# A change to a kernel

A Trainium2 kernel in raw Bass. Each change is traced through the code before it is run; then its result is given, and at the end why.

## The inputs

From the reference program:

~~~python
D_MODEL = 1024
BATCH = 1
SEQ = 256
DEPTH = 1
CHUNK = 64
SSM_INNER = 1024
SSM_HEAD_DIM = 64
SSM_HEADS = SSM_INNER // SSM_HEAD_DIM
SSM_GROUPS = 2
SSM_STATE = 128
SSM_CONV = 4
SSM_CONV_DIM = SSM_INNER + 2 * SSM_GROUPS * SSM_STATE
LRU_WIDTH = 1024
LRU_BLOCKS = 16
LRU_BLOCK = LRU_WIDTH // LRU_BLOCKS
LRU_CONV = 4
LRU_C = 8.0
FFN_DIM = 3072
FFN_CONV = 3
N_BRANCHES = 2
RMS_EPS = 1e-6
IN_SPLITS = (
    SSM_INNER,
    SSM_INNER + SSM_CONV_DIM,
    SSM_INNER + SSM_CONV_DIM + SSM_HEADS,
    SSM_INNER + SSM_CONV_DIM + SSM_HEADS + LRU_WIDTH,
    SSM_INNER + SSM_CONV_DIM + SSM_HEADS + 2 * LRU_WIDTH,
)
N_IN = SSM_INNER + SSM_CONV_DIM + SSM_HEADS + 2 * LRU_WIDTH + N_BRANCHES * D_MODEL
N_BRANCH = 4
BRANCH_W = D_MODEL // 2
DN_HEADS = 4
DN_DK = BRANCH_W // DN_HEADS
DN_DV = BRANCH_W // DN_HEADS
DN_CHUNK = 64
CONV_W = 4
GM_GROUPS = 4
GM_CH = BRANCH_W // GM_GROUPS
GM_CHUNK = 128
SW_HEADS = 8
SW_KV_HEADS = 2
SW_HD = BRANCH_W // SW_HEADS
def setup_inputs(seed=0):
    out = dict(first_inputs(seed))
    for name, value in second_inputs(seed + 1).items():
        if name != "x":
            out[name + "_2"] = value
    return out
def setup_inputs(seed=0):
    import zlib
    import numpy as np
    out = dict(_drawn_inputs(seed))
    spreads = {}
    factors = {'lru_br': 27.634,
     'lru_bi': 8.0,
     'gate_b': 7.344,
     'ffn_conv_b': 2.719,
     'norm_mem_2': 8.0,
     'gm_norm_2': 15.675,
     'sinks_2': 42.408,
     'a_log_2': 4.158,
     'dt_bias_2': 3.186,
     'dn_norm_2': 8.0,
     'spatial_b_2': 8.0}
    for name, (base, spread) in spreads.items():
        noise = np.random.default_rng([zlib.crc32(name.encode()), seed]).standard_normal(out[name].shape)
        drawn = base * np.exp(spread * noise) if base else spread * noise
        out[name] = __import__('jax').numpy.asarray(drawn.astype(out[name].dtype))
    for name, factor in factors.items():
        out[name] = (out[name] * factor).astype(out[name].dtype)
    return out
~~~

## The kernel

This version passes the check below. Parts that the changes do not touch are left out, as marked.

~~~python
from contextlib import ExitStack
import numpy as np
import concourse.bass as bass
from concourse import mybir
F = mybir.dt.float32
R = mybir.dt.float32r
BF = mybir.dt.bfloat16
I32 = mybir.dt.int32
ALU = mybir.AluOpType
ACT = mybir.ActivationFunctionType
AX = mybir.AxisListType
MUL, ADD, SUB, MAX, MIN = ALU.mult, ALU.add, ALU.subtract, ALU.max, ALU.min
P = 128
T = 256
D = 1024
# ... lines 16 to 132 left out
class Tally:
    def __init__(self, sem):
        self.sem, self.n, self.at = sem, 0, {}
    def now(self, *event):
        self.n += 1
        self.at[event] = self.n
        return self.sem, 1
    def of(self, *event):
        return self.sem, self.at.get(event, 1) if Tally.counting else self.at[event]
    def also(self, *event):
        self.at[event] = self.n
# ... lines 144 to 155 left out
FIRST, LAST = {}, {}
for _q, (_c, _u) in enumerate(UNITS):
    FIRST.setdefault(STREAM[_c][0], _q)
    LAST[STREAM[_c][0]] = _q
# ... lines 160 to 162 left out
class Walk:
    def __init__(self, split):
        self.split, self.q, self.split_to, self.t, self.lanes = split, 0, 0, 0, []
    def unit(self, ahead=NS - 1):
        q = self.q
        self.q += 1
        self.ahead(min(q + ahead, NU - 1))
        return q
    def ahead(self, q):
        while self.split_to <= q:
            if self.split_to != SPARE:
                self.split(self.split_to)
            self.split_to += 1
# ... lines 176 to 187 left out
    def until(self, t):
        while self.t < t:
            yield
    def cols(self, name, together=False, mid=None):
        assert FIRST[name] == self.q, (name, self.q)
        n = LAST[name] - FIRST[name] + 1
        for j in range(n):
            self.unit(NS - 1 - j if together else NS - 1)
            if mid is not None and j < n - 1:
                mid()
            if not together:
                self.tick()
# ... lines 200 to 245 left out
    before, had = {}, {}
    for name, b in bank.items():
        before[name] = had.get(b)
# ... lines 249 to 253 left out
T_HEAD = 25
# ... lines 255 to 262 left out
TURN_BANK = {"fpre": [7, 0, 3, 4]}
TILE_BANK = [[3, 0], [4, 5]]
DN_SEQ = [("kt0", "D"), ("kt1", "D"), ("nq", "D"), ("vt0", "D"), ("vt1", "D"), ("kk0", "D"), ("kk1", "D"), ("tl", "A")]
# ... lines 266 to 273 stand in the diff
    return 3 + (DN_AT[name] + 1) % 3
def build_program(nc, first, gates, ws, par, con, masks, bd, rows, swt, xin, xtok, min_, post, decay, gates2, out):
    ctx = ExitStack()
    with ctx:
# ... lines 278 to 301 left out
        BR = sb("br", [P, 2, 2048], R)
        def ar(kb, *shape):
            n = 1
            for k in shape:
                n *= k
            v = ARENA[:, kb * 256:kb * 256 + n]
            if len(shape) == 2:
                return v.rearrange("p (a b) -> p a b", a=shape[0])
            if len(shape) == 3:
                return v.rearrange("p (a b c) -> p a b c", a=shape[0], b=shape[1])
            return v
# ... lines 313 to 322 left out
        SM = sb("sm", [P, 394])
        NW = SM[:, 304:352].rearrange("p (a b) -> p a b", a=3)
# ... lines 325 to 328 left out
        INCL, SAME, INCS = cn("incl"), cn("same"), cn("incs")
# ... lines 330 to 346 left out
        BGC, BGF = ar(78, 8, 128).rearrange("p g (f e) -> p g f e", f=2), ar(82, 4, T)
# ... lines 348 to 353 left out
        YBh, YBl = (BR[:, i, :].rearrange("p (k t) -> p k t", k=8) for i in range(2))
# ... lines 355 to 367 left out
        SWPT = (PW[:, 384:768], ar(60, 384))
        XQ = ar(19, 4, T)
        GU, GV = ar(23, 2, 512), ar(27, 2, 512)
# ... lines 371 to 376 stand in the diff
        swtT, GROW = ar(46, 4, 128), ar(44, 512)
        DL, DLT = (bdT[:, 8 * i:8 * i + 4, :].rearrange("p k e -> p (k e)").rearrange("p (f h e) -> p f h e", f=2, h=4)
                   for i in range(2))
        WC = [ar(kb, 2, 4, 64) for kb in (4, 8, 78, 82, 86)]
        U, S = ar(4, 2, 4, 128), ar(78, 4, 128)
# ... lines 382 to 387 left out
        VSUM = SM[:, 280:282]
        lam = SM[:, 0:40].rearrange("p (a b) -> p a b", a=5)
        sp2 = SM[:, 40:48]
        hbr, hbi, hgb = SM[:, 48:56], SM[:, 56:64], SM[:, 64:80]
        aneg, nsp4, an2 = SM[:, 256:272], SM[:, 88:96], SM[:, 80:84]
        cols_dt = SM[:, 96:160].rearrange("p (a b) -> p a b", a=4)
# ... lines 394 to 403 left out
        DLAST = SM[:, 256:272].rearrange("p (h c) -> p h c", h=4)
# ... lines 405 to 411 left out
        def heads(bank):
            return PB[bank][:, :].rearrange("p (h e) -> p h e", h=4)
# ... lines 414 to 424 left out
        hi, lo, unit = tally("split_hi"), tally("split_lo"), tally("unit")
        a_xw, d_xw = tally("xw_hi"), tally("xw_lo")
        a_sq, d_add, p_norm, d_rs = tally("norm_square"), tally("norm_add"), tally("norm_sum"), tally("norm_rsqrt")
# ... lines 428 to 433 left out
        g_dn = tally("dn_pool")
# ... lines 435 to 442 left out
        p_dn, a_dn, d_dn = tally("dn_pe"), tally("dn_act"), tally("dn_dve")
# ... lines 444 to 545 left out
        def pe_program(e):
            walk = Walk(lambda q: None)
            def mm(o, l, r, st=True, sp=True):
                return e.matmul(o, l, r, start=st, stop=sp, skip_group_check=True)
# ... lines 550 to 560 left out
            def chunk(name, xh, xl, beside=()):
                b, n = BANK[name], LAST[name] - FIRST[name] + 1
                for j in range(n):
                    q = walk.unit()
                    wh, wl = weights(q, 8)
                    high_ready(q)
                    if j == 0:
                        bank_free(name)
                    if j == 1 and name == "mk1":
                        low_ready(q)
                        for k in range(8):
                            if (j, k) in beside:
                                beside[j, k]()
                            mm(half(b, j), wh[:, k, :], xh[:, k, :], k == 0, False)
                            mm(half(b, j), wh[:, k, :], xl[:, k, :], False, False)
                            m = mm(half(b, j), wl[:, k, :], xh[:, k, :], False, k == 7)
                            if k == 4:
                                walk.mid()
                        m.then_inc(*unit.now(q))
                        walk.tick()
                        continue
                    for k in range(8):
                        if (j, k) in beside:
                            beside[j, k]()
                        if k == 6:
                            walk.mid()
                        mm(half(b, j), wh[:, k, :], xh[:, k, :], k == 0, False)
                        mm(half(b, j), wh[:, k, :], xl[:, k, :], False, False)
                    low_ready(q)
                    for k in range(8):
                        m = mm(half(b, j), wl[:, k, :], xh[:, k, :], False, k == 7)
                    m.then_inc(*unit.now(q))
                    walk.tick()
# ... lines 594 to 720 left out
            def mix_sums():
                e.wait_ge(s_con, 16)
                e.wait_ge(*d_add.of("mix", 3))
                column_sums(7, 0, [SC0[:, 0, :]], True, True).then_inc(*p_norm.now("mix", "sum"))
# ... lines 725 to 727 left out
            def norm_sums_last(tag, bank, sq):
                e.wait_ge(*a_sq.of(tag, 3))
# ... lines 730 to 733 left out
            def norm_spread(tag, bank):
                e.wait_ge(*d_rs.of(tag))
                spread(bank, 0, 0, True).then_inc(*p_norm.now(tag, "row"))
            def ssd_lane():
# ... lines 738 to 752 left out
                for g in range(2):
# ... lines 754 to 756 left out
                    e.wait_ge(*(d_ssd.of("cb", 0) if g else d_ev.of("xbc0")))
# ... lines 758 to 767 left out
                def y_pair(t):
                    yb = 5 + t % 2
                    e.wait_ge(*d_ssd.of("dec", 2 * t + 1))
                    if t >= 2:
                        e.wait_ge(*d_ssd.of("y", t - 2))
                    elif t == 0:
                        e.wait_ge(*d_cv.of("xbc3"))
                    else:
                        e.wait_ge(*d_dt.of("cols"))
                    for q in (2 * t, 2 * t + 1):
                        o, dq = PB[yb][64 * (q % 2):64 * (q % 2) + 64, :], DEC[q % 8]
# ... lines 779 to 787 stand in the diff
                    m = column_sums(3, 2 * g, [SSQ[:, 4 * g, :]], g == 0, g == 1)
                m.then_inc(*p_ssd.now("gsum"))
                yield from walk.until(55)
                e.wait_ge(*d_rs.of("ssd"))
# ... lines 792 to 808 left out
            def rows_lane():
# ... lines 810 to 817 left out
                mm(PB[6][:, 24:32], SAME[:, :], SM[:, 152:160]).then_inc(*p_rw.now("gc"))
# ... lines 819 to 824 left out
            def dn_lane():
                q_, k_, v_ = QKV[:, 0:4, :], QKV[:, 4:8, :], QKV[:, 8:12, :]
                CHUNK = [slice(0, 64), slice(64, 128)]
                def bank(name):
                    n = DN_AT[name]
                    if n >= 3:
                        e.wait_ge(*dn_emptied(DN_SEQ[n - 3][0]))
                    return PB[dn_bank(name)]
                def prods(name, l, r):
                    ps = bank(name)
# ... lines 835 to 838 left out
                    m.then_inc(*p_dn.now(name))
                def turn64(name, l):
                    ps, i64 = bank(name), cn("ident64", 64)
# ... lines 842 to 846 left out
                def by_value(name, f, l, r):
                    ps = bank(name)
                    for h in range(4):
                        for r_ in CHUNK:
                            m = mm(ps[r_, 128 * h:128 * h + 128], l[r_, f, h, :], r[r_, f, h, :])
                    m.then_inc(*p_dn.now(name))
                def turn(name, tiles):
                    ps = bank(name)
                    for h, t in enumerate(tiles):
                        m = tr(ps[:, 128 * h:128 * h + 128], t)
                    m.then_inc(*p_dn.now(name))
# ... lines 858 to 862 left out
                e.wait_ge(*a_dn.of("sq"))
                for h in range(4):
                    m = column_sums(dn_bank("nq"), 2 * h, [QSQ[:, h, :]], h == 0, h == 3)
                m.then_inc(*p_dn.now("nq"))
# ... lines 867 to 870 left out
                for p in range(2):
                    yield from walk.until(171 + 3 * p)
                    ps = bank(f"kk{p}")
# ... lines 874 to 879 left out
                    m.then_inc(*p_dn.now(f"kk{p}"))
# ... lines 881 to 883 left out
                Q = WC[4]
                for level, d, dT, d2, d2T in dn_levels():
# ... lines 886 to 889 left out
                    else:
                        e.wait_ge(*a_dn.of(f"sq{level - 1}t"))
                        e.wait_ge(*(d_dn.of("q0") if level == 1 else d_dn.of("inv0")))
                        prods(f"inv{level - 1}", d, Q)
# ... lines 894 to 897 left out
                e.wait_ge(*a_dn.of("sq2n"))
                e.wait_ge(*d_dn.of("inv1"))
                prods("inv2", WC[2], Q)
                for n, name in enumerate((32, 64)):
# ... lines 902 to 904 left out
                    turn64(f"qt{name}", Q)
                    e.wait_ge(*d_dn.of("c", name))
                    prods(f"cq{name}", C, Q)
                    yield from walk.until((191, 194)[n])
                    e.wait_ge(*a_dn.of(f"cq{name}"))
# ... lines 910 to 930 stand in the diff
                        for h in range(4):
# ... lines 932 to 945 stand in the diff
                for i in range(2):
                    if i:
                        yield
# ... lines 949 to 1051 left out
            def normed_low(tag):
                return lambda k: e.wait_ge(*(g_hl if k % 2 and tag == "mix" else d_hl).of(tag, k))
# ... lines 1054 to 1058 left out
            for i in range(4):
# ... lines 1060 to 1062 left out
                for k in (2 * i, 2 * i + 1):
                    e.wait_ge(*d_xw.of(k))
                    mm(PB[6][0:32, 0:T], DTS[:, k, :], YBh[:, k, :], k == 0, False)
                    m = mm(PB[6][0:16, 0:T], DTS[:, k, 0:16], YBl[:, k, :], False, k == 7)
                if i == 3:
                    m.then_inc(*p_dt.now("dt"))
                cs = [(half(BANK["xbc4"], c), slice(128 * c, 128 * c + 128)) for c in range(2)]
                e.wait_ge(*(hi.of(q) if i % 2 else hi.of(q, "first")))
                for k in (2 * i, 2 * i + 1):
                    for o, w in cs:
                        mm(o, wh[:, k % 4, w], YBh[:, k, :], k == 0 and w.start == 0, False)
                        mm(o, wh[:, k % 4, w], YBl[:, k, :], False, False)
                e.wait_ge(*(lo.of(q) if i % 2 else lo.of(q, "first")))
                for k in (2 * i, 2 * i + 1):
                    for o, w in cs:
                        m = mm(o, wl[:, k % 4, w], YBh[:, k, :], False, k == 7)
# ... lines 1079 to 1085 stand in the diff
            for i in range(1, 4):
                chunk(f"g{i}", Hh, Hl)
                chunk(f"xbc{i}", Hh, Hl)
            for i in range(4):
                chunk(f"lx{i}", Hh, Hl)
                chunk(f"z{i}", Hh, Hl)
            for i in range(4):
                chunk(f"ly{i}", Hh, Hl)
            for i in range(4, 8):
                chunk(f"g{i}", Hh, Hl)
# ... lines 1096 to 1099 left out
            for i in range(4):
                chunk(f"pl{i}", YBh, YBl, {(0, 2 * q): hidden(q) for q in range(4)} if i == 0 else ())
# ... lines 1102 to 1110 left out
            for _ in out_project(["wo0_0", "wo1_0", "wo0_1", "wo1_1"], "mixpost", YBh, YBl, lambda i: e.wait_ge(*d_mg.of(i)), 4):
# ... lines 1112 to 1243 left out
        def act_program(e):
# ... lines 1245 to 1255 left out
            def act(o, i, f, bias=0.0, scale=1.0):
                return e.activation(o, i, f, bias=bias, scale=scale)
# ... lines 1258 to 1277 left out
            def root(tag, kind, tt):
# ... lines 1279 to 1396 left out
            def lru_lane():
# ... lines 1398 to 1424 left out
                for q in range(4):
# ... lines 1426 to 1428 left out
                    act(YBh[:, sl, :], XC[:, sl, :], ACT.Copy).then_inc(*a_yb.now(q))
                yield
            def rows_lane():
# ... lines 1432 to 1434 left out
                act(r16, PB[6][0:16, 0:T], ACT.Copy).then_inc(*a_rw.now("raw"))
# ... lines 1436 to 1447 left out
                act(r12, PB[6][0:12, 32:288], ACT.Copy).then_inc(*a_rw.now("rows"))
                yield
            def dn_lane():
# ... lines 1451 to 1454 left out
                def empty(name, o):
                    e.wait_ge(*p_dn.of(name))
                    act(o, compact(dn_bank(name)), ACT.Copy).then_inc(*a_dn.now(name))
                yield from walk.until(161)
                e.wait_ge(*a_silu.of("dnq1"))
                act(QSQ, QKV[:, 0:4, :], ACT.Square).then_inc(*a_dn.now("sq"))
                yield from walk.until(162)
                for hf in range(2):
                    e.wait_ge(*p_dn.of(f"kt{hf}"))
                    head_squares(heads(dn_bank(f"kt{hf}")), VB, KSUM, hf, a_dn.now("ksq", hf))
                for p in range(2):
                    yield from walk.until(170 + 2 * p)
                    e.wait_ge(*g_dn.of("seg", p))
                    act(ET[:, :, 2 * p:2 * p + 2, :], ET[:, :, 2 * p:2 * p + 2, :], ACT.Exp).then_inc(*a_dn.now("dec", p))
# ... lines 1469 to 1474 left out
                        empty(f"sq{level}t", d2T)
                for n, name in enumerate((32, 64)):
                    yield from walk.until((189, 192)[n])
# ... lines 1478 to 1498 stand in the diff
                        head_squares(OTK[:, c - 2, :, :], KT, OSUM, c - 2, a_dn.now("osq", c - 2))
                yield
            def softmax_exp(ex, ps, spans, which, scale, done):
                mx, nm, sm_, es = soft_stats(which)
                for i, (a_, b_) in enumerate(spans):
                    m = e.activation(ex[:, a_:b_], ps[:, a_:b_], ACT.Exp, bias=nm[:, i:i + 1], scale=scale, accum_out=sm_[:, i:i + 1])
                m.then_inc(*done)
            def gm_xm_lane():
# ... lines 1507 to 1510 left out
                for h in range(4):
# ... lines 1512 to 1520 left out
                    act(PX[:, 512:1024], PB[7][:, :], ACT.Copy).then_inc(*a_xm.now("pt", h))
                for gp in range(2):
                    yield from walk.until(196 + 2 * gp)
                    e.wait_ge(*p_gm.of("t", gp))
                    act(BRB[1][0][:, 2 * gp:2 * gp + 2, :], two(7), ACT.Copy).then_inc(*a_br.now(1, gp))
                yield
            def sw_lane():
                mx, nm, sm_, es = soft_stats(1)
                for n, (i, a_) in enumerate(SW_ORDER):
# ... lines 1530 to 1535 left out
                    act(SWPT[a_], PB[6][:, 0:384], ACT.Copy).then_inc(*a_sw.now("pt", i, a_))
# ... lines 1537 to 1539 left out
            act(SM[:, 392:393], SM[:, 392:393], ACT.Sqrt)
            e.wait_ge(s_first, 16)
            act(DTS[:, :, 0:16], DTX, ACT.Copy).then_inc(*a_dt.now("w"))
            for i in range(4):
                e.wait_ge(s_x[i], 16)
                for k in (2 * i, 2 * i + 1):
# ... lines 1546 to 1560 stand in the diff
            h_parts("mix", SC1)
            walk.unit()
            walk.tick()
            def gates(i):
# ... lines 1565 to 1574 left out
            def xbc_first(i):
                name = f"xbc{i}"
                if name in RAW_CHUNKS:
                    e.wait_ge(*d_ev.of(name))
                    src = [RAWX[RAW_CHUNKS[name]][:, j, :] for j in range(2)]
                else:
# ... lines 1581 to 1588 stand in the diff
                gates(i)
                xbc_first(i - 1)
                walk.cols(f"xbc{i}")
# ... lines 1592 to 1601 left out
            for i in range(4):
                walk.cols(f"ly{i}")
                chunk_done(f"ly{i}")
                act(LY[:, 2 * i:2 * i + 2, :], two(BANK[f"ly{i}"]), ACT.Copy).then_inc(*a_ev.now(f"ly{i}"))
# ... lines 1606 to 1609 left out
            for i in range(4):
                walk.cols(f"pl{i}")
                if i == 2:
                    for k in range(8):
                        e.wait_ge(*d_ssd.of("ya", k))
                        act(Hh[:, k, :], XBC[:, k, :], ACT.Copy).then_inc(*a_ya.now(k))
            e.wait_ge(s_mem, 16)
            e.wait_ge(*d_yb.of(3))
            for i in range(4):
                act(MEMQ[:, 2 * i:2 * i + 2, :], MEMF[:, 2 * i:2 * i + 2, :], ACT.Square).then_inc(*a_sq.now("mem", i))
            for i in range(4):
                walk.cols(f"ps{i}")
                e.wait_ge(*d_ev.of("sum", f"ps{i}"))
                act(YBh[:, 2 * i:2 * i + 2, :], MG[:, 2 * i:2 * i + 2, :], ACT.Copy, scale=0.5).then_inc(*a_mg.now(i))
# ... lines 1624 to 1626 left out
            for q in range(4):
# ... lines 1628 to 1631 left out
                act(Hh[:, sl, :], MEMF[:, sl, :], ACT.Copy).then_inc(*a_mh.now(1, q))
# ... lines 1633 to 1637 left out
            for j in range(24):
                name = f"fu{j}"
                walk.cols(name, j == 0)
                e.wait_ge(*(d_ev.of(name) if name in APART else unit.of(LAST[name])))
# ... lines 1642 to 1767 left out
        def dve_program(e):
# ... lines 1769 to 1777 left out
            def tt(o, a, b, op):
                return e.tensor_tensor(o, a, b, op)
            tt_ = tt
            def ts(o, a, s1, op0, s2=None, op1=None):
                if op1 is None:
                    return e.tensor_scalar(o, a, s1, None, op0)
                return e.tensor_scalar(o, a, s1, s2, op0, op1)
# ... lines 1785 to 1968 left out
            def ffn_lane():
# ... lines 1970 to 1978 left out
                tt(YBl[:, 7, :], FF[:, 1, :], YBh[:, 7, :].bitcast(F), SUB).then_inc(*d_fp.now("low"))
                yield
            def ssd_lane():
                yield from walk.until(4)
                e.wait_ge(*p_dt.of("raw"))
                e.wait_ge(*d_rs.of("mix"))
# ... lines 1985 to 1991 left out
                stt(adt, dtc, -1.0, aneg.unsqueeze(1).to_broadcast([P, 2, 16]), MUL, MUL).then_inc(*d_dt.now("adt"))
# ... lines 1993 to 1995 left out
                ts(cols_dt[:, 2:4, :], PB[6][:, 32:64].rearrange("p (a b) -> p a b", a=2), -1.0, MUL).then_inc(*d_dt.now("cols"))
# ... lines 1997 to 2005 left out
                for (q, hf), t in T_XDT.items():
                    yield from walk.until(t)
                    e.wait_ge(*p_ssd.of("xt", q, hf))
                    tt(XDT[:, hf, 8 * q:8 * q + 8, :], PB[3][:, :].rearrange("p (h e) -> p h e", h=8),
                       cols_dt[:, hf, 8 * q:8 * q + 8].unsqueeze(2).to_broadcast([P, 8, 64]), MUL).then_inc(*d_ssd.now("xdt", q, hf))
                def skip(t):
                    e.wait_ge(*p_ssd.of("y", t))
                    stt(XBC[:, t, :], XBC[:, t, :], pc("dskip", t), PB[5 + t % 2][:, 0:T], MUL, ADD).then_inc(*d_ssd.now("y", t))
                def seg(h):
# ... lines 2015 to 2018 left out
                    for i, sl in enumerate((slice(0, T), slice(T, 384))):
                        m = ts(DEC[h % 8][:, sl], ACS[:, h, 128 * i:T], cols_dt[:, 2 + i, h:h + 1], ADD, 0.0, MIN)
                    m.then_inc(*d_ssd.now("seg", h))
                yield from walk.until(T_HEAD - 1)
                seg(0)
                for h in range(16):
# ... lines 2025 to 2038 stand in the diff
                    sl = slice(2 * t, 2 * t + 2)
                    e.wait_ge(*d_ssd.of("y", 2 * t + 1))
                    e.wait_ge(*d_ev.of(f"z{t}"))
# ... lines 2042 to 2050 left out
                rsqrt("ssd", NW, 3, 4, 512, p_ssd.of("gsum"))
# ... lines 2052 to 2058 left out
            def lru_lane():
                yield from walk.until(19)
                ts(lam[:, 0, :], pc("lam", 0, 8), -1.0, MUL).then_inc(*d_lru.now("nlam"))
                e.wait_ge(*d_lru.last())
                yield from softplus(d_lru, 19, lam[:, 0, :], lam[:, 4, :], [lam[:, i, :] for i in (1, 2, 3)], a_lru.of("exp"))
                ts(sp2, lam[:, 4, :], 2.0, MUL).then_inc(*d_lru.now("sp2"))
                ts(nsp4, lam[:, 4, :], -4.0, MUL).then_inc(*d_lru.now("nsp4"))
# ... lines 2066 to 2087 left out
                for q in range(4):
# ... lines 2089 to 2091 left out
                    tt(YBl[:, sl, :], XC[:, sl, :], YBh[:, sl, :].bitcast(F), SUB).then_inc(*d_yb.now(q))
# ... lines 2093 to 2115 left out
            def dn_lane():
                v_of = dn_bank
                MASKS = {n: cn(n, 64).unsqueeze(1).unsqueeze(1).to_broadcast([P, 2, 4, 64])
                         for n in ("up16", "low16", "b32", "b64", "ident64")}
                Q = WC[4]
                def update(name, op):
                    e.wait_ge(*p_dn.of(name))
                    tt(Q, Q, compact(v_of(name)), op).then_inc(*d_dn.now(name))
# ... lines 2124 to 2126 left out
                ts(HDNN, pc("dnn"), 0.5, MUL).then_inc(*d_dn.now("hdnn"))
                e.wait_ge(*d_rw.of("bge"))
                for hf in range(2):
                    e.wait_ge(*a_dn.of("ksq", hf))
                    by_token(KBE[:, hf, :, :], heads(v_of(f"kt{hf}")), bge[:, hf, :]).then_inc(*d_dn.now("kbe", hf))
                yield from walk.until(163)
                e.wait_ge(*p_dn.of("nq"))
                ts(QEPS.rearrange("p (f h) -> p f h", f=2), PB[v_of("nq")][:, 0:8].rearrange("p (h f) -> p f h", f=2),
                   128 * EPS, MUL, 128 * EPS * EPS, ADD).then_inc(*d_dn.now("nq"))
                ts(NW[:, 1, 0:8], KSUM, EPS, ADD).then_inc(*d_rs.now("dnk", "v"))
                newton("dnk", NW, 8)
                kr, kv = (NW[:, i, 0:8].rearrange("p (a b) -> p a b", a=2) for i in range(2))
                e.wait_ge(*d_rs.of("dnk"))
                stt(VBS, kv, -2.0, kr, MUL, MUL).then_inc(*d_dn.now("norm"))
# ... lines 2141 to 2146 left out
                for hf in range(2):
                    by_token(KT[:, hf, :, :], heads(v_of(f"kt{hf}")), KTS[:, hf, :]).then_inc(*d_dn.now(f"kt{hf}"))
                for hf in range(2):
                    yield from walk.until(165 + 2 * hf)
                    e.wait_ge(*p_dn.of(f"vt{hf}"))
                    e.wait_ge(*d_dn.of("vbs"))
                    by_token(VB[:, hf, :, :], heads(v_of(f"vt{hf}")), VBS[:, hf, :]).then_inc(*d_dn.now(f"vt{hf}"))
                for p in range(2):
                    yield from walk.until(172 + 3 * p)
                    e.wait_ge(*p_dn.of(f"kk{p}"))
                    e.wait_ge(*a_dn.of("dec", p))
                    kk = PB[v_of(f"kk{p}")][:, :].rearrange("p (h f w e) -> p h f w e", h=2, f=2, w=2)
                    for h in (2 * p, 2 * p + 1):
# ... lines 2160 to 2163 left out
                            e.wait_ge(*d_dn.of("l", h, f))
                            stt(ET[:, f, h, :], kk[:, h % 2, f, 0, :], KINV[:, f, h:h + 1], ET[:, f, h, :], MUL,
                                MUL).then_inc(*d_dn.now("at", h, f))
# ... lines 2167 to 2173 stand in the diff
                e.wait_ge(*d_dn.of("lb", 3))
                tt(WC[1], DLT, MASKS["up16"], MUL).then_inc(*d_dn.now("dtb"))
                yield from walk.until(179)
                e.wait_ge(*a_dn.of("tl"))
                tt(WC[0], DL, MASKS["low16"], MUL).then_inc(*d_dn.now("db"))
                e.wait_ge(*d_dn.of("dtb"))
                tt(Q, MASKS["ident64"], WC[1], SUB).then_inc(*d_dn.now("q0"))
# ... lines 2181 to 2187 left out
                    update(f"inv{name}", SUB)
                for c in range(4):
                    hf, r = c // 2, slice(64 * (c % 2), 64 * (c % 2) + 64)
# ... lines 2191 to 2203 stand in the diff
                            m = stt(S[:, h, :], S[:, h, :], DLAST[:, h, c:c + 1], PB[v_of(f"kv{c}")][:, 128 * h:128 * h + 128], MUL, ADD)
                        m.then_inc(*d_dn.now(f"kv{c}"))
                        d_dn.also("s", c + 1)
                    if c > 1:
                        e.wait_ge(*p_dn.of(f"o{c - 2}"))
                        e.wait_ge(*a_dn.of(f"vn{2 * c - 3}"))
                        if c == 2:
                            e.wait_ge(*g_dn.of("zero"))
                        tt(OTK[:, c - 2, :, :], OTK[:, c - 2, :, :], heads(v_of(f"o{c - 2}")), ADD).then_inc(*d_dn.now(f"o{c - 2}"))
                yield
            def dn_out_lane():
                yield from walk.until(207)
                e.wait_ge(*a_dn.of("osq", 1))
                e.wait_ge(*d_dn.of("nq"))
                stt(NW[:, 1, 0:8], OSUM, 1.0 / 128, QEPS, MUL, ADD).then_inc(*d_rs.now("dno", "v"))
                newton("dno", NW, 8)
                yield from walk.until(209)
                e.wait_ge(*d_rs.of("dno"))
# ... lines 2222 to 2224 left out
                for i in range(2):
                    yield from walk.until(212 + i)
                    sl = slice(2 * i, 2 * i + 2)
                    e.wait_ge(*p_dn.of(f"ot{i}"))
                    e.wait_ge(*d_ev.of("dnz1"))
                    stt(QKV[:, sl, :], two(dn_bank(f"ot{i}")), HDNN, DZ[:, sl, :], MUL, MUL).then_inc(*d_dn.now("y", i))
# ... lines 2231 to 2236 left out
            def gm_xm_lane():
                yield from walk.until(168)
                e.wait_ge(s_sp, 32)
                tt(swtT, swtT, INCL[:, :].unsqueeze(1).to_broadcast([P, 4, P]), MUL).then_inc(*d_gm.now("ws"))
                yield from walk.until(169)
                e.wait_ge(*a_gm.of("sq", 1))
                ts(NW2[:, 1, 0:2], VSUM, 1.0 / 512, MUL, EPS, ADD).then_inc(*d_rs.now("gm", "v"))
                newton("gm", NW2, 2)
                e.wait_ge(*d_rs.of("gm"))
# ... lines 2246 to 2257 left out
                for h in range(4):
# ... lines 2259 to 2268 left out
                    for i, (a_, b_) in enumerate(XM_SPANS):
                        ts(ex[:, a_:b_], ex[:, a_:b_], sm_[:, i:i + 1], MUL).then_inc(*d_xm.now("p", h, i))
# ... lines 2271 to 2286 left out
            def sw_lane():
# ... lines 2288 to 2292 left out
                for n, (i_, a_) in enumerate(SW_ORDER):
# ... lines 2294 to 2300 left out
                    ts(nm, mx, -0.125, MUL, NSINK[:, h:h + 1], MIN).then_inc(*d_sw.now("max", i_, a_))
# ... lines 2302 to 2306 left out
                    for i, (f_, t_) in enumerate(SW_SPANS):
                        ts(ex[:, f_:t_], ex[:, f_:t_], sm_[:, i:i + 1], MUL).then_inc(*d_sw.now("p", i_, a_, i))
# ... lines 2309 to 2316 left out
            e.memset(SM[:, 392:393], 1.0).then_inc(*d_const.now("one"))
# ... lines 2318 to 2320 left out
            for i in range(4):
                for k in (2 * i, 2 * i + 1):
                    e.wait_ge(*a_xw.of(k))
                    stt(YBl[:, k, :], X[:, k, :], WMIX[:, k:k + 1], YBh[:, k, :].bitcast(F), MUL, SUB).then_inc(*d_xw.now(k))
# ... lines 2325 to 2330 stand in the diff
            e.wait_ge(*a_sq.of("mix", 3))
            e.wait_ge(*d_add.of("mix", 1))
# ... lines 2333 to 2340 stand in the diff
            e.wait_ge(*d_rs.of("mix", "v"))
            ts(h, v, -0.5, MUL).then_inc(*d_rs.now("mix", "half"))
            e.wait_ge(*a_sq.of("mix", "root"))
            e.reciprocal(o, r).then_inc(*d_rs.now("mix", "guess"))
            e.wait_ge(*d_rs.last())
            tt(t, o, o, MUL).then_inc(*d_rs.now("mix", "oo"))
            e.wait_ge(*d_rs.last())
            tt(t, t, h, MUL).then_inc(*d_rs.now("mix", "t"))
            e.wait_ge(*d_rs.last())
            stt(o, t, 1.5, o, ADD, MUL).then_inc(*d_rs.now("mix"))
# ... lines 2351 to 2355 left out
            h_parts("mix", SC1, X, WMIX, 7, {4: 5})
# ... lines 2357 to 2360 left out
            ts(hbr, pc("br", 0, 8), 0.5, MUL)
            ts(hbi, pc("bi", 0, 8), 0.5, MUL)
            ts(hgb, pc("gb", 0, 16), 0.5, MUL).then_inc(*d_const.now("hb"))
            def xbc_taps(i):
                name = f"xbc{i}"
                src = [half(BANK[name], j) for j in range(2)]
                if name in RAW_CHUNKS:
                    tmp = RAWX[RAW_CHUNKS[name]]
                    chunk_done(name)
# ... lines 2370 to 2379 stand in the diff
                walk.cols(f"xbc{i}")
            for i in range(4):
                name = f"lx{i}"
# ... lines 2383 to 2405 left out
            def merge(i):
# ... lines 2407 to 2413 left out
                stt(YBl[:, 2 * i:2 * i + 2, :], o, 0.5, YBh[:, 2 * i:2 * i + 2, :].bitcast(F), MUL, SUB).then_inc(*d_mg.now(i))
            square_adds("mem", MEMQ)
            e.wait_ge(*a_sq.of("mem", 3))
# ... lines 2417 to 2520 left out
        def pool_program(e):
            walk = Walk(lambda q: None)
            def tt(o, a, b, op):
                return e.tensor_tensor(o, a, b, op)
# ... lines 2525 to 2534 left out
            def ffn_lane():
                for j in range(23):
                    yield from walk.until(T_FU[j] + 2)
                    e.wait_ge(*a_fh.of(j))
                    tt(YBl[:, j % 8, :], FF[:, j % 2, :], YBh[:, j % 8, :].bitcast(F), SUB).then_inc(*g_fl.now(j))
                yield
            def lru_lane():
                tr, ti = SC0, SC1
                for q in range(4):
                    yield from walk.until(36 + 2 * q)
                    sl = slice(2 * q, 2 * q + 2)
                    e.wait_ge(*a_lru.of("root"))
                    tt(ti[:, sl, :], ti[:, sl, :], XC[:, sl, :], MUL).then_inc(*g_lru.now("bx", q))
                yield
            def dn_lane():
                for h in range(4):
                    yield from walk.until(166 + h)
                    if h == 0:
                        e.wait_ge(s_gates[1], 48)
                        e.wait_ge(*p_dn.of("nq"))
                        e.wait_ge(*d_rw.of("ngc"))
                        e.memset(SWK2, 0.0).then_inc(*g_dn.now("pads"))
                    tt(ET[:, :, h, :], BGC[:, 4 + h, :, :], ngc[:, :, 4 + h:5 + h].to_broadcast([P, 2, 64]), ADD).then_inc(*g_dn.now("diff", h))
                    e.wait_ge(*g_dn.of("diff", h))
# ... lines 2559 to 2564 stand in the diff
                    e.wait_ge(*p_dn.of("inv64"))
                    e.tensor_copy(WQ[c][:, :, r], QKV[:, 0:4, 64 * c:64 * c + 64]).then_inc(*g_dn.now("q", c))
                e.wait_ge(*p_dn.of("wb"))
                e.memset(OTK[0:64, 0, :, :], 0.0).then_inc(*g_dn.now("zero"))
# ... lines 2569 to 2571 left out
            walk.cols("xbc5")
            h_low("mix", SC1)
            walk.cols("xbc0")
            walk.cols("g0", True)
# ... lines 2576 to 2677 left out
    cols = {
        "mixpre": rows(i["mix_pre_norm"]), "cw": rows(i["ssm_conv_w"]),
        "cb": rows(i["ssm_conv_b"]), "snorm": rows(i["ssm_norm"]), "dskip": tiles(np.repeat(i["ssm_d"][0], 64)),
        "lcw": rows(i["lru_conv_w"]), "lcb": rows(i["lru_conv_b"]), "br": tiles(i["lru_br"][0].reshape(-1)),
        "bi": tiles(i["lru_bi"][0].reshape(-1)), "lam": rows(i["lru_lambda"]), "gb": rows(i["gate_b"]),
        "fpre": rows(i["ffn_pre_norm"]), "fcw": rows(i["ffn_conv_w"]),
# ... lines 2684 to 2721 left out
~~~

## The check

Each version is built for the chip and then run in the instruction-level simulator with its race detector on. The run must end, and the outputs must be finite and agree with the reference within bounds. A version can fail by a data race, a semaphore race, a deadlock, NaN or inf, wrong values, a read of memory that it has not written, or a refusal by the build. The simulator fills memory that was never written with NaN and refuses most reads of bytes that still belong to an earlier tile.

## Change 1, to the kernel above

~~~diff
--- before.py
+++ after.py
@@ -266,8 +266,8 @@
 DN_SEQ += [("sq0n", "A"), ("sq0t", "A"), ("inv0", "D"), ("sq1n", "A"), ("sq1t", "A"), ("inv1", "D"), ("sq2n", "A"), ("inv2", "D")]
 for _l in (32, 64):
     DN_SEQ += [(f"qt{_l}", "A"), (f"cq{_l}", "A"), (f"inv{_l}", "D")]
-DN_SEQ += [("u0", "A"), ("u1", "A"), ("wa", "A"), ("wb", "A")]
-DN_SEQ += [("kv0", "D"), ("vn1", "A"), ("kv1", "D"), ("o0", "D"), ("vn2", "A"), ("kv2", "D"), ("vn3", "A"), ("o1", "D")]
+DN_SEQ += [("wa", "A"), ("wb", "A"), ("u0", "A"), ("kv0", "D"), ("vn1", "A"), ("kv1", "D"), ("u1", "A")]
+DN_SEQ += [("o0", "D"), ("vn2", "A"), ("kv2", "D"), ("vn3", "A"), ("o1", "D")]
 DN_SEQ += [("ot0", "D"), ("ot1", "D")]
 DN_AT = {name: n for n, (name, _) in enumerate(DN_SEQ)}
 def dn_bank(name):
@@ -371,6 +371,7 @@
         XZ, SZ, DZ = ar(31, 4, T), ar(35, 4, T), ar(52, 4, T)
         ROW = ar(56, 6, T)
         KT, VB, KBE = ar(62, 2, 4, 128), ar(66, 2, 4, 128), ar(70, 2, 4, 128)
+        KTA, ONBY = ar(76, 4, 128), SM[:, 192:196]
         OTK, ONT = ar(70, 2, 4, 128), ar(66, 2, 4, 128)
         ET = ar(74, 2, 4, 64)
         QSQ = ar(74, 4, T)
@@ -779,9 +780,10 @@
                         mm(o[:, 0:T], XDT[:, 0, q, :], dq[:, 0:T], True, False)
                         m = mm(o[:, 128:T], XDT[:, 1, q, :], dq[:, T:384], False, True)
                     m.then_inc(*p_ssd.now("y", t))
-                for t in range(8):
-                    yield from walk.until(T_HEAD + 2 * t + 4)
+                for t in range(0, 8, 2):
+                    yield from walk.until(T_HEAD + 2 * t + 6)
                     y_pair(t)
+                    y_pair(t + 1)
                 yield from walk.until(53)
                 e.wait_ge(*d_ssd.of("gsum", 1))
                 for g in range(2):
@@ -910,21 +912,24 @@
                     prods(f"inv{name}", Mq, Y)
                 yield from walk.until(196)
                 e.wait_ge(*d_dn.of("inv64"))
-                for hf in range(2):
-                    by_value(f"u{hf}", hf, Q, VB)
-                yield
                 pa, pb = bank("wa"), bank("wb")
                 for h in range(4):
-                    mm(pb[:, 64 * h:64 * h + 64], KBE[64:128, 0, h, :], Q[64:128, 0, h, :])
-                    m = mm(pa[:, 64 * h:64 * h + 64], KBE[0:64, 1, h, :], Q[0:64, 1, h, :])
+                    for f_ in CHUNK:
+                        mm(pb[f_, 64 * h:64 * h + 64], KBE[64:128, 0, h, f_], Q[64:128, 0, h, :])
+                        m = mm(pa[f_, 64 * h:64 * h + 64], KBE[0:64, 1, h, f_], Q[0:64, 1, h, :])
                 m.then_inc(*p_dn.now("wa"))
                 for h in range(4):
-                    m = mm(pb[:, 256 + 64 * h:320 + 64 * h], KBE[64:128, 1, h, :], Q[64:128, 1, h, :])
+                    for f_ in CHUNK:
+                        m = mm(pb[f_, 256 + 64 * h:320 + 64 * h], KBE[64:128, 1, h, f_], Q[64:128, 1, h, :])
                 m.then_inc(*p_dn.now("wb"))
+                by_value("u0", 0, Q, VB)
+                keys = (KTA, KT[:, 0, :, :], KT[:, 1, :, :])
                 for c in range(4):
-                    hf, r = c // 2, slice(64 * (c % 2), 64 * (c % 2) + 64)
+                    hf = c // 2
                     if c > 0:
                         yield from walk.until(198 + 2 * c)
+                        if c == 1:
+                            e.wait_ge(*a_dn.of("wb"))
                         e.wait_ge(*d_dn.of("s", c))
                         e.wait_ge(*g_dn.of("q", c))
                         ps = bank(f"vn{c}")
@@ -932,14 +937,16 @@
                             m = mm(ps[:, 128 * h:128 * h + 128], WQ[c][:, h, :], S[:, h, :])
                         m.then_inc(*p_dn.now(f"vn{c}"))
                     yield from walk.until(199 + 2 * c)
-                    e.wait_ge(*(d_dn.of(f"vn{c}") if c else a_dn.of("wb")))
+                    e.wait_ge(*(d_dn.of(f"vn{c}") if c else a_dn.of("u0")))
                     if c < 3:
+                        e.wait_ge(*g_dn.of("keys", c))
                         ps = bank(f"kv{c}")
                         for h in range(4):
-                            m = mm(ps[:, 128 * h:128 * h + 128], KT[r, hf, h, :], U[r, hf, h, :])
+                            m = mm(ps[:, 128 * h:128 * h + 128], keys[c][:, h, :], U[:, hf, h, :])
                         m.then_inc(*p_dn.now(f"kv{c}"))
                     if c == 1:
                         yield
+                        by_value("u1", 1, Q, VB)
                     if c % 2:
                         by_value(f"o{hf}", hf, ET, U)
                 yield from walk.until(211)
@@ -1079,7 +1086,7 @@
                 if i % 2:
                     m.then_inc(*unit.now(q))
                     walk.tick()
-            chunk("xbc5", YBh, YBl, {(0, 3): mix_sums, (1, 4): lambda: norm_spread("mix", 7)})
+            chunk("xbc5", YBh, YBl, {(1, 0): mix_sums, (1, 6): lambda: norm_spread("mix", 7)})
             chunk("xbc0", YBh, YBl)
             chunk_by_units("g0", Hh, Hl, normed_high("mix"), normed_low("mix"))
             e.wait_ge(*d_const.of("row"))
@@ -1478,21 +1485,24 @@
                     empty(f"qt{name}", WC[2])
                     empty(f"cq{name}", WC[1])
                 yield from walk.until(196)
-                for hf in range(2):
-                    e.wait_ge(*p_dn.of(f"u{hf}"))
-                    act(U[:, hf, :, :], heads(dn_bank(f"u{hf}")), ACT.Copy).then_inc(*a_dn.now(f"u{hf}"))
-                yield
                 e.wait_ge(*p_dn.of("wa"))
                 act(WQ[2][:, :, 0:64], compact(dn_bank("wa"))[:, 0, :, :], ACT.Copy).then_inc(*a_dn.now("wa"))
                 e.wait_ge(*p_dn.of("wb"))
                 for f, c in enumerate((1, 3)):
                     m = act(WQ[c][:, :, 64:128], compact(dn_bank("wb"))[:, f, :, :], ACT.Copy)
                 m.then_inc(*a_dn.now("wb"))
+                e.wait_ge(*p_dn.of("u0"))
+                act(U[:, 0, :, :], heads(dn_bank("u0")), ACT.Copy).then_inc(*a_dn.now("u0"))
                 for c in range(1, 4):
                     hf, r, o = c // 2, slice(64 * (c % 2), 64 * (c % 2) + 64), slice(64 - 64 * (c % 2), 128 - 64 * (c % 2))
                     yield from walk.until(198 + 2 * c)
                     e.wait_ge(*d_dn.of(f"vn{c}"))
                     act(OTK[r, hf, :, :], heads(dn_bank(f"vn{c}"))[o, :, :], ACT.Copy).then_inc(*a_dn.now(f"vn{c}"))
+                    if c == 1:
+                        yield from walk.until(201)
+                        yield
+                        e.wait_ge(*p_dn.of("u1"))
+                        act(U[:, 1, :, :], heads(dn_bank("u1")), ACT.Copy).then_inc(*a_dn.now("u1"))
                     if c > 1:
                         yield from walk.until(200 + 2 * c)
                         e.wait_ge(*d_dn.of(f"o{c - 2}"))
@@ -1546,15 +1556,16 @@
                     act(YBh[:, k, :], X[:, k, :], ACT.Copy, scale=WMIX[:, k:k + 1]).then_inc(*a_xw.now(k))
                 split_early(i)
             for i in range(4):
+                if i == 2:
+                    walk.split_to = 2
+                    walk.unit(2)
                 act(SC0[:, 2 * i:2 * i + 2, :], X[:, 2 * i:2 * i + 2, :], ACT.Square).then_inc(*a_sq.now("mix", i))
-            walk.split_to = 2
-            walk.unit(2)
-            e.wait_ge(*d_rs.of("mix", "v"))
-            act(NW[:, 2, 0:2], NW[:, 1, 0:2], ACT.Sqrt).then_inc(*a_sq.now("mix", "root"))
             walk.tick()
             e.wait_ge(*p_dt.of("dt"))
             walk.unit(2)
             walk.tick()
+            e.wait_ge(*d_rs.of("mix", "v"))
+            act(NW[:, 2, 0:2], NW[:, 1, 0:2], ACT.Sqrt).then_inc(*a_sq.now("mix", "root"))
             e.wait_ge(s_par, 16)
             walk.unit()
             walk.tick()
@@ -1581,8 +1592,10 @@
                     chunk_done(name)
                     src = [half(BANK[name], j) for j in range(2)]
                 conv_first(name, [(src[j], XBC[:, 2 * i + j, :], 2 * i + j) for j in range(2)], "cw", 12, 4, "cb")
+            walk.ahead(FIRST["xbc0"] + 4)
             xbc_first(4)
             walk.cols("xbc0")
+            walk.ahead(LAST["g0"] + 2)
             xbc_first(5)
             gates(0)
             for i in range(1, 4):
@@ -2025,14 +2038,16 @@
                     yield from walk.until(T_HEAD + h)
                     if h < 15:
                         seg(h + 1)
-                    if h % 2 == 1 and h > 3:
-                        skip((h - 5) // 2)
+                    if h in (7, 8, 11, 12, 15):
+                        skip((h - 7) // 4 * 2 + (h + 1) % 4)
                     dec = DEC[h % 8]
                     e.wait_ge(*a_ssd.of("exp", h))
                     tt(dec, dec, CBT[:, h // 8, :], MUL).then_inc(*d_ssd.now("dec", h))
-                yield from walk.until(42)
+                yield from walk.until(41)
+                skip(5)
+                yield from walk.until(44)
                 skip(6)
-                yield from walk.until(44)
+                yield from walk.until(45)
                 skip(7)
                 for t in range(4):
                     yield from walk.until(45 + t)
@@ -2167,7 +2182,9 @@
                         d_dn.also(f"kk{p}")
                         tt(DLT[:, :, h, :], DLT[:, :, h, :], BGC[:, h, :, :], MUL).then_inc(*d_dn.now("lb", h))
                     if p == 0:
-                        e.tensor_copy(DLAST, BGF[:, :, 63:T:64])
+                        e.tensor_copy(DLAST, BGF[:, :, 63:T:64]).then_inc(*d_dn.now("dlast"))
+                        e.wait_ge(*d_dn.of("dlast"))
+                        ts(ONBY, DLAST[:, :, 1], SAME[:, 0:1], MUL, SAME[:, 64:65], ADD).then_inc(*d_dn.now("on_by"))
                     tt(QKV[:, 2 * p:2 * p + 2, :], QKV[:, 2 * p:2 * p + 2, :], BGF[:, 2 * p:2 * p + 2, :],
                        MUL).then_inc(*d_dn.now("qg", p))
                 yield from walk.until(178)
@@ -2191,13 +2208,15 @@
                     if c > 0:
                         yield from walk.until(198 + 2 * c)
                         e.wait_ge(*p_dn.of(f"vn{c}"))
+                        if c == 2:
+                            e.wait_ge(*a_dn.of("u1"))
                         tt(U[r, hf, :, :], U[r, hf, :, :], PB[v_of(f"vn{c}")][r, :].rearrange("p (h e) -> p h e", h=4),
                            SUB).then_inc(*d_dn.now(f"vn{c}"))
                     yield from walk.until(199 + 2 * c)
-                    if c == 0:
-                        e.wait_ge(*p_dn.of("kv0"))
-                        e.tensor_copy(S, heads(v_of("kv0"))).then_inc(*d_dn.now("kv0"))
-                        d_dn.also("s", 1)
+                    if c < 2:
+                        e.wait_ge(*p_dn.of(f"kv{c}"))
+                        e.tensor_copy(S, heads(v_of(f"kv{c}"))).then_inc(*d_dn.now(f"kv{c}"))
+                        d_dn.also("s", c + 1)
                     elif c < 3:
                         e.wait_ge(*p_dn.of(f"kv{c}"))
                         for h in range(4):
@@ -2325,6 +2344,8 @@
                 split_early(i)
             e.wait_ge(*a_sq.of("mix", 1))
             tt(SC0[:, 0:2, :], SC0[:, 0:2, :], SC0[:, 2:4, :], ADD).then_inc(*d_add.now("mix", 0))
+            walk.split_to = 2
+            walk.unit(2)
             e.wait_ge(*d_add.of("mix", 0))
             e.wait_ge(*a_sq.of("mix", 2))
             tt(SC0[:, 0:2, :], SC0[:, 0:2, :], SC0[:, 4:6, :], ADD).then_inc(*d_add.now("mix", 1))
@@ -2333,8 +2354,6 @@
             tt(SC0[:, 0:2, :], SC0[:, 0:2, :], SC0[:, 6:8, :], ADD).then_inc(*d_add.now("mix", 2))
             e.wait_ge(*d_add.of("mix", 2))
             tt(SC0[:, 0, :], SC0[:, 0, :], SC0[:, 1, :], ADD).then_inc(*d_add.now("mix", 3))
-            walk.split_to = 2
-            walk.unit(2)
             o, v, r, t, h = NW[:, 0, 0:2], NW[:, 1, 0:2], NW[:, 2, 0:2], NW[:, 2, 2:4], NW[:, 1, 2:4]
             e.wait_ge(*p_norm.of("mix", "sum"))
             ts(v, PB[7][:, 0:2], 1.0 / 1024, MUL, EPS, ADD).then_inc(*d_rs.now("mix", "v"))
@@ -2370,10 +2389,11 @@
                     tt(tmp, two(BANK[name]), ROWR.unsqueeze(1).to_broadcast([P, 2, T]), MUL).then_inc(*d_ev.now(name))
                     src = [tmp[:, j, :] for j in range(2)]
                 taps(name, [(src[j], XBC[:, 2 * i + j, :], 2 * i + j) for j in range(2)], "cw", 12, 4, i == 0)
+            walk.ahead(FIRST["xbc0"] + 4)
             xbc_taps(4)
             walk.cols("xbc0")
+            walk.cols("g0", True)
             xbc_taps(5)
-            walk.cols("g0", True)
             for i in range(1, 4):
                 walk.cols(f"g{i}")
                 xbc_taps(i - 1)
@@ -2559,6 +2579,14 @@
                     m = tt(ET[:, :, h, :], ET[:, :, h, :], maskD[:, :].unsqueeze(1).to_broadcast([P, 2, 64]), ADD)
                     if h % 2:
                         m.then_inc(*g_dn.now("seg", h // 2))
+                yield from walk.until(172)
+                e.wait_ge(*d_dn.of("kt1"))
+                first = SAME[:, 0:1]
+                e.tensor_scalar(KTA, KT[:, 0, :, :], first, None, MUL).then_inc(*g_dn.now("keys", 0))
+                e.tensor_scalar(KT[:, 1, :, :], KT[:, 1, :, :], first, None, MUL).then_inc(*g_dn.now("keys", 2))
+                e.wait_ge(*d_dn.of("on_by"))
+                e.wait_ge(*g_dn.of("keys", 0))
+                tt(KT[:, 0, :, :], KT[:, 0, :, :], ONBY.unsqueeze(2).to_broadcast([P, 4, 128]), MUL).then_inc(*g_dn.now("keys", 1))
                 for c in range(1, 4):
                     yield from walk.until(195 + c)
                     r = slice(64 - 64 * (c % 2), 128 - 64 * (c % 2))
~~~

### Trace

1. Hunks in order.
- `DN_SEQ`: wa, wb, u0, kv0, vn1, kv1, u1, o0, vn2, kv2, vn3, o1 replaces the old tail; banks 3 to 5.
- New `KTA = ar(76, 4, 128)`, `ONBY = SM[:, 192:196]`.
- PE `y_pair` runs two at a time, at t = 31, 35, 39, 43.
- PE delta-net tail: wa/wb split by output half, u1 late, kv over 128 rows from `keys`.
- `mix_sums`/`norm_spread` move to (1,0)/(1,6) of xbc5.
- ACT tail: wa, wb, u0 drained first, u1 after vn1.
- ACT start: unit(2) between squares, root moved later; `walk.ahead(...)` added twice.
- DVE skips at other h; `ONBY` built; vn2 waits u1; kv1 becomes a copy.
- DVE start: unit(2) earlier; `walk.ahead`; `cols("g0", True)` before `xbc_taps(5)`.
- Pool: writes `KTA`, scales `KT[:, 1]` and `KT[:, 0]`.

2. Bank rotation. The first 8 entries, 8 more and 6 more put wa at n = 22. With 3 + (n+1)%3: wa 5, wb 3, u0 4, kv0 5, vn1 3, kv1 4, u1 5, o0 3, vn2 4, kv2 5, vn3 3, o1 4, ot0 5, ot1 3. PE calls `bank()` in exactly this order. Each waits for entry n-3: kv0 on a(wa), vn1 on a(wb), kv1 on a(u0), u1 on d(kv0), o0 on a(vn1), vn2 on d(kv1), kv2 on a(u1), vn3 on d(o0), o1 on a(vn2). The producers carry the matching A or D letter.

3. Does the tail lock? ACT: wa, wb, u0, vn1 (needs d vn1), u1 (needs p u1), vn2, osq0. PE: kv0, vn1, kv1, u1, o0, vn2, kv2. DVE: kv0, vn1, kv1, then vn2 with p vn2 and a u1. PE u1 needs only d(kv0); o0 needs a(vn1), which ACT issues before waiting for u1. PE vn3 needs d(o0), which DVE gives in its c=2 trip, before waiting for p vn3. No cycle.

4. Does U hold the right data over 128 rows? kv0 reads U[:, 0] after a(u0); rows 64-127 hold finite u0, and KTA is zero there. DVE vn1 overwrites U[64:128, 0] only after p vn1, which follows kv0 on PE; the Trainium skill's TensorE page says matmuls start and complete in program order. kv2 reads U[:, 1] after d(vn2), which waited a(u1). DVE vn3 writes rows 64-127 after p vn3, behind kv2. Every row is written before it is read.

5. Values. kv1 multiplies KT0 by `ONBY` = DLAST[...,1] on the first half and 1 on the second, taking SAME as the 64-block mask. The sum is d1·K0ᵀU0 + K1ᵀU1, the old `stt` result for c=1, so a plain copy into S is right. The copy over S follows p kv1, hence PE's read of S in vn1. kv2 uses masked KT1 and the old `stt` with DLAST c=2. The two `ONBY` pointer scalars share a dtype, which the VectorE page requires; `dlast` is waited for before the read.

6. Key writes on Pool. KT is read only after `d_dn.of("kt1")`, behind kt0 on the same queue. `keys 0` reads KT0, `keys 1` overwrites it after waiting for `keys 0` and on_by. PE waits keys c for c = 0, 1, 2. KTA (units 76 to 78) lies on the upper half of QSQ (74 to 78); Pool passed `p_dn.of("nq")`, the last printed QSQ reader, at h == 0. BGC and S begin at 78. ET ends at 76. Other tenants of 76 and of SM 192:196 are in left-out lines. DVE reaches on_by at t=172 needing a dec 0, from Pool seg 0 issued earlier: no cycle. ACT's `head_squares(..., KT, ...)` scratch follows d(o0), itself behind kv2 on DVE.

7. wa/wb halves: lhsT `KBE[64:128, 0, h, f_]` is K=64, M=64, output at 0 or 64. All pb writers use rows 64-127, all pa writers rows 0-63, so no two row tiles meet in one bank. Each matmul opens and closes alone, so a cleared bit harms nothing. WQ written before u0/u1 run: Pool already writes the interleaved halves of the same tiles after inv64, so WQ cannot share bytes with VB or Q. Q is now read at t≈202; a later tenant of unit 86 is not printed. OTK over KBE waits on wb or later events.

8. y pairs. Skips: h=7→0, 8→1, 11→2, 12→3, 15→4, then 5, 6, 7 at 41, 44, 45. y0, y1 at t=31 need dec 1, dec 3. seg(8) at t=32 rewrites DEC[0], read by y0 issued at 31. y2/y3 at 35 need dec 5/7 and d y0 (32), d y1 (33). seg(12) at 36 follows y2. y4/y5 at 39: dec 9/11, skips at 36/37. y6/y7 at 43: dec 13/15, skips at 40/41. Every event comes in an earlier slot.

9. Start chain. PE unit 3 needs hi(3) before (1,0). ACT: squares, unit(2), p_dt, unit(2) splitting 3, then waits `v`. DVE has split 2, added mix 3 and waits the sum, which PE issues once hi(3) is there. Then v, root, d_rs, norm_spread at k=6; low(3) is wanted only after that loop. No cycle. The `s_con` wait moves past a PE tick; lanes there are left out.

10. DVE `cols("g0", True)` before `xbc_taps(5)`. ACT's `xbc_first(5)` may wait d_ev of xbc5, if raw. DVE first needs hi splits up to 6+NS-1. ACT's `walk.ahead(LAST["g0"] + 2)` gives 9, taking units xbc4 0-1, xbc5 2-3, xbc0 4-5, g0 6-7. These agree at NS = 4; NS is not printed, but +4 over FIRST xbc0 (8 = 5+3) fits the same value. With NS = 5, DVE would want unit 10 and lock. At NS = 4, split 8 needs unit 4 and split 9 unit 5, neither waiting on the xbc4 or xbc5 taps unless banks coincide.

11. Forecast: no printed line fails. The riskiest new access is Pool's in-place scaling of KT and its write to KTA over QSQ, closed by the kt1, keys 0, on_by and nq waits. The remaining doubt is the unseen NS, the SM columns 192:196 and unit 76. A pass is expected.

Verdict before the run: it passes the check (chance of passing: 70 in 100).

### Result

The version passed the check. It also gave the right result on a Trainium2 chip.

## Why change 1 passed

A near version deadlocked:

~~~text
DeadlockException: Deadlock detected!
simulate(): machine quiescent with 31 timeline(s) still parked — deadlock:
  core 0 I-2362: parked on SemWait { wait: SyncWait { sync_type: semaphore, id: 138, ant_name: Some("s_norm_sum"), wait_mode: sem_ge_imm, wait_value: Some(1), wait_reg: None }, receive_overhead_ns: 7 }
  core 0 I-4591: parked on SemWait { wait: SyncWait { sync_type: semaphore, id: 141, ant_name: Some("s_h_hi"), wait_mode: sem_ge_imm, wait_value: Some(2), wait_reg: None }, receive_overhead_ns: 35 }
[cut]
~~~

From that version to this one:

~~~diff
--- before.py
+++ after.py
@@ -1561,10 +1561,10 @@
                     walk.unit(2)
                 act(SC0[:, 2 * i:2 * i + 2, :], X[:, 2 * i:2 * i + 2, :], ACT.Square).then_inc(*a_sq.now("mix", i))
-            e.wait_ge(*d_rs.of("mix", "v"))
-            act(NW[:, 2, 0:2], NW[:, 1, 0:2], ACT.Sqrt).then_inc(*a_sq.now("mix", "root"))
             walk.tick()
             e.wait_ge(*p_dt.of("dt"))
             walk.unit(2)
             walk.tick()
+            e.wait_ge(*d_rs.of("mix", "v"))
+            act(NW[:, 2, 0:2], NW[:, 1, 0:2], ACT.Sqrt).then_inc(*a_sq.now("mix", "root"))
             e.wait_ge(s_par, 16)
             walk.unit()
~~~

The easiest place to break is the start-up chain. The change moves `mix_sums` to `(1, 0)` of xbc5. In `chunk`, `high_ready(q)` for that chunk's second unit, number 3, runs before any `beside` entry. So the norm sum now needs ACT's high split of unit 3. DVE forms `v` only after `e.wait_ge(*p_norm.of("mix", "sum"))`, and ACT's root waits `d_rs.of("mix", "v")`.

On ACT the first `walk.unit(2)` splits unit 2 and the second splits unit 3. This version issues the root after the second call, so no engine waits on a later item of its own queue.

The near version put the wait for `v` before that second call. ACT then waits for DVE, DVE for PE's sum, and PE for the split that ACT has not issued. The message fits: `s_norm_sum` parked at 1 is DVE's wait for the first increment of `p_norm`, whose tally is "norm_sum". The `s_h_hi` wait for 2 is likely a downstream consumer of the normalised rows. The PE and ACT ends of the cycle lie in the cut part, so they are likely, not shown.

The deciding rule comes from the code: a wait must not precede, on its own in-order queue, the instruction that its producer chain needs. The message shows only DVE's end of the cycle; the two versions differ only in this order, and the one with the split first passes.

The trace in hindsight. The forecast was right. Step 9 decided it: `hi(3)` comes before the sum, and ACT splits unit 3 before it waits for `v`. Step 10 rested on a guess, NS = 4 and unprinted bank reuse; the pass settles only that the chosen look-ahead does not lock, and its NS = 5 case was not run. Steps 6 and 7 left open other tenants of unit 76, columns 192 to 195 of SM and unit 86, and step 9 left the moved `s_con` wait open. The race-checked pass and the right result on the chip show no fault there.

To carry over. When a producer's work is moved behind a later weight unit, check that every engine whose split of that unit is waited for ahead of that work issues that split before it waits on anything derived from that work.
